# A change to a kernel

A Trainium2 kernel in raw Bass. Each change is traced through the code before it is run; then its result is given, and at the end why.

## The inputs

From the reference program:

~~~python
D_MODEL = 1024
BATCH = 1
SEQ = 256
DEPTH = 2
GRID_W = 64
CTX_LEN = 256
D_INNER = 2 * D_MODEL
SSD_WIDTH = D_INNER // 2
SSD_HEAD_DIM = 64
SSD_HEADS = SSD_WIDTH // SSD_HEAD_DIM
SSD_GROUPS = 2
SSD_STATE = 128
SSD_TAPS = 5
SSD_CHUNK = 128
CONF_WIDTH = D_INNER // 4
CONF_TAPS = 31
SC_WIDTH = D_INNER // 4
SC_TAPS = 3
D_FF = 2816
N_MOD = 9
MACARON_WEIGHT = 0.5
EPS = 1e-6
GN = SSD_GROUPS * SSD_STATE
XBC_WIDTH = SSD_WIDTH + 2 * GN
SSD_IN = XBC_WIDTH + 2 * SSD_HEADS
IN_WIDTH = SSD_IN + SSD_WIDTH + 2 * CONF_WIDTH + 3 * SC_WIDTH
kernel_name = "hybrid_ssd_conformer_shortconv_dit_block"
_drawn_inputs = setup_inputs
def setup_inputs(seed: int = 0) -> dict:
    key = jax.random.key(seed)
    ks = iter(jax.random.split(key, 32))
    nrm = lambda shape, s: jax.random.normal(next(ks), shape, jnp.float32) * s
    L = DEPTH
    dt0 = jnp.exp(jax.random.uniform(next(ks), (L, 2, SSD_HEADS), jnp.float32, np.log(1e-3), np.log(1e-1)))
    return {
        'x': nrm((BATCH, SEQ, D_MODEL), 1.0),
        'c': nrm((BATCH, D_MODEL), 1.0),
        'ctx': nrm((BATCH, CTX_LEN, D_MODEL), 1.0),
        'c_ctx': nrm((D_MODEL,), 1.0),
        'w_mod': nrm((L, D_MODEL, N_MOD * D_MODEL), D_MODEL ** -0.5),
        'b_mod': nrm((L, N_MOD * D_MODEL), 0.02),
        'norm_pre': 1.0 + nrm((L, 3, D_MODEL), 0.05),
        'norm_post': 1.0 + nrm((L, 3, D_MODEL), 0.05),
        'ffn_w_gate': nrm((L, 2, D_MODEL, D_FF), D_MODEL ** -0.5),
        'ffn_w_up': nrm((L, 2, D_MODEL, D_FF), D_MODEL ** -0.5),
        'ffn_w_down': nrm((L, 2, D_FF, D_MODEL), D_FF ** -0.5),
        'w_in': nrm((L, D_MODEL, IN_WIDTH), D_MODEL ** -0.5),
        'ssd_conv_w': nrm((L, SSD_TAPS, XBC_WIDTH), SSD_TAPS ** -0.5),
        'ssd_conv_b': nrm((L, XBC_WIDTH), 0.02),
        'ssd_dt_bias': dt0 + jnp.log(-jnp.expm1(-dt0)),
        'ssd_a_log': jnp.log(jax.random.uniform(next(ks), (L, 2, SSD_HEADS), jnp.float32, 1.0, 16.0)),
        'ssd_d': 1.0 + nrm((L, SSD_HEADS), 0.1),
        'ssd_norm': 1.0 + nrm((L, SSD_WIDTH), 0.05),
        'conf_conv_w': nrm((L, CONF_TAPS, CONF_WIDTH), CONF_TAPS ** -0.5),
        'conf_conv_b': nrm((L, CONF_WIDTH), 0.02),
        'conf_ln_g': 1.0 + nrm((L, CONF_WIDTH), 0.05),
        'conf_ln_b': nrm((L, CONF_WIDTH), 0.02),
        'sc_conv_w': nrm((L, SC_TAPS, SC_WIDTH), SC_TAPS ** -0.5),
        'sc_conv_b': nrm((L, SC_WIDTH), 0.02),
        'w_out': nrm((L, D_INNER, D_MODEL), D_INNER ** -0.5),
    }
def setup_inputs(seed=0):
    import zlib
    import numpy as np
    out = dict(_drawn_inputs(seed))
    spreads = {}
    factors = {'ssd_conv_b': 7.398,
     'ssd_d': 6.263,
     'ssd_norm': 3.129,
     'conf_conv_b': 8.0,
     'conf_ln_g': 5.852,
     'conf_ln_b': 35.163,
     'sc_conv_b': 7.854,
     'ctx': 4.19}
    for name, (base, spread) in spreads.items():
        noise = np.random.default_rng([zlib.crc32(name.encode()), seed]).standard_normal(out[name].shape)
        drawn = base * np.exp(spread * noise) if base else spread * noise
        out[name] = jnp.asarray(drawn.astype(out[name].dtype))
    for name, factor in factors.items():
        out[name] = (out[name] * factor).astype(out[name].dtype)
    return out
~~~

## The kernel

This version passes the check below. Parts that the changes do not touch are left out, as marked.

~~~python
from contextlib import ExitStack
import concourse.bass as bass
from concourse import mybir
F32 = mybir.dt.float32
F32R = mybir.dt.float32r
BF16 = mybir.dt.bfloat16
ALU = mybir.AluOpType
ACT = mybir.ActivationFunctionType
P = 128
CTX = 256
TOK = 512
TT = TOK // P
# ... lines 13 to 17 left out
class Signal:
    def __init__(self, sem):
        self.sem, self.base, self.count = sem, 0, 0
    def inc(self, n=1):
        self.count += n
        return self.sem
    def at(self, k):
        return k + self.base if not isinstance(k, int) or k > 0 else self.base
    def landed(self, k):
        return 16 * k + self.base
    def own(self, but=0):
        return self.count - but
# ... lines 30 to 40 left out
        self.K, self.trips, self.fori = K, end - first, eng.Fori(first, end)
    def __enter__(self):
        self.before = [s.count for s in self.K.signals]
# ... lines 44 to 54 left out
def weight_hi(K, act, panel_k, slot, half, kn, nth):
    act.wait_ge(K.raw_full[slot].sem, K.raw_full[slot].landed(panel_k))
    act.wait_ge(K.half_done.sem, K.half_done.at(nth - 1))
    ins = K.nc.scalar.activation(K.wh[:, half, 0:kn, :], K.raw[:, slot, 0:kn, half * P:half * P + P],
                                              ACT.Copy)
    ins.then_inc(K.hi_done.inc(), 1)
def weight_lo(K, dve, slot, half, kn, nth):
    dve.wait_ge(K.hi_done.sem, K.hi_done.at(nth + 1))
    ins = K.nc.vector.tensor_tensor(K.wl[:, half, 0:kn, :], K.raw[:, slot, 0:kn, half * P:half * P + P],
                                                 r32(K.wh[:, half, 0:kn, :]), ALU.subtract)
    ins.then_inc(K.lo_done.inc(), 1)
def split_ahead_act(K, act):
    act.wait_ge(K.raw_full[0].sem, K.raw_full[0].own())
    act.wait_ge(K.half_done.sem, K.half_done.own())
    for half in range(2):
        ins = K.nc.scalar.activation(K.wh[:, half, :, :], K.raw[:, 0, :, half * P:half * P + P], ACT.Copy)
        ins.then_inc(K.hi_done.inc(), 1)
def split_ahead_dve(K, dve):
    for half in range(2):
        dve.wait_ge(K.hi_done.sem, K.hi_done.own(1 - half))
        ins = K.nc.vector.tensor_tensor(K.wl[:, half, :, :], K.raw[:, 0, :, half * P:half * P + P],
                                        r32(K.wh[:, half, :, :]), ALU.subtract)
        ins.then_inc(K.lo_done.inc(), 1)
def product_half(K, pe, bank, half, kn, xh, xl, tok, first, last, nth, ready=None, after_k=None):
    t0, tn = tok
    pe.wait_ge(K.lo_done.sem, K.lo_done.at(nth + 1))
# ... lines 81 to 86 left out
        ins = K.nc.tensor.matmul(bank[:, 0:tn], K.wl[:, half, k, :], h, start=False, stop=last and k == kn - 1)
# ... lines 88 to 96 left out
    ins = K.nc.scalar.activation(K.mod_split[:, 0], K.raw_mod[:, :, parity * P:parity * P + P], ACT.Copy)
# ... lines 98 to 100 left out
    ins = K.nc.vector.tensor_tensor(K.mod_split[:, 1], K.raw_mod[:, :, parity * P:parity * P + P],
                                                r32(K.mod_split[:, 0]), ALU.subtract)
# ... lines 103 to 109 left out
        ins = K.nc.tensor.matmul(out, cond, split[:, :, k, :], start=k == 0, stop=k == 7)
    ins.then_inc(K.mod_mm.inc(), 1)
def mod_row(K, dve, panel):
# ... lines 113 to 118 left out
    K.nc.vector.tensor_tensor(rows, rows, parts[:, 1], ALU.add).then_inc(K.mod_row.inc(), 1)
# ... lines 120 to 123 left out
        ins = K.nc.tensor.matmul(K.bank[7][:, 2 * t:2 * t + 2], K.rows[:, t * P:t * P + P], K.fold[:, :],
                                 start=True, stop=True)
# ... lines 126 to 129 left out
    ins = K.nc.vector.tensor_tensor(K.mod[:, layer, bass.ds(q, 2), :],
                                                  K.bank[7][:, 0:4].rearrange("p (q s) -> p q s", s=2), bias, ALU.add)
    ins.then_inc(K.mod_evac.inc(), 1)
def stats_pe(K, pe, src, tok, j, n, nth):
    pe.wait_ge(K.sq_ready.sem, K.sq_ready.at(nth + 1))
    for t in range(tok[1] // P):
        ins = K.nc.tensor.matmul(K.bank[5][:, t:t + 1], src[:, t * P:t * P + P], K.ones[:, 0:1],
                                 start=j == 0 and t == 0, stop=j == n - 1, skip_group_check=True)
    ins.then_inc(K.stat_done.inc(), 1)
def rstd_dve(K, dve, tok, width, stats, nth):
    n = tok[1] // P
    dve.wait_ge(K.stat_done.sem, K.stat_done.at(stats))
    ins = K.nc.vector.tensor_scalar(K.ms[:, 0:n], K.bank[5][:, 0:n], 1.0 / width, EPS, ALU.mult, ALU.add)
    ins.then_inc(K.dve_step.inc(), 1)
    dve.wait_ge(K.dve_step.sem, K.dve_step.own())
    K.nc.vector.reciprocal(K.ms[:, 0:n], K.ms[:, 0:n]).then_inc(K.ms_ready.inc(), 1)
    dve.wait_ge(K.rstd_ready.sem, K.rstd_ready.at(nth))
    ins = K.nc.vector.tensor_tensor(
              K.diag[:, 0:n, :], K.ident[:, :].unsqueeze(1).to_broadcast([P, n, P]),
              K.rstd[:, 0:n].unsqueeze(2).to_broadcast([P, n, P]), ALU.mult)
    ins.then_inc(K.diag_ready.inc(), 1)
def rstd_act(K, act, tok, nth):
    n = tok[1] // P
    act.wait_ge(K.ms_ready.sem, K.ms_ready.at(nth))
    K.nc.scalar.activation(K.rstd[:, 0:n], K.ms[:, 0:n], ACT.Sqrt).then_inc(K.rstd_ready.inc(), 1)
def rstd_pe(K, pe, tok, nth):
    n = tok[1]
    pe.wait_ge(K.diag_ready.sem, K.diag_ready.at(nth))
    ins = K.nc.tensor.matmul(K.bank[6][:, 0:n], K.ones[:, :],
                                           K.diag[:, 0:n // P, :].rearrange("p t n -> p (t n)"), start=True, stop=True)
    ins.then_inc(K.rb_ready.inc(), 1)
def next_rms_act(K, act, tok, stats, nth):
    t0, tn = tok
    for j in range(8):
        act.wait_ge(K.res_ready.sem, K.res_ready.at(j + 1))
        act.wait_ge(K.stat_done.sem, K.stat_done.at(stats + j - 1))
        ins = K.nc.scalar.activation(K.sq[:, j % 2, 0:tn], K.res[:, j, t0:t0 + tn], ACT.Square)
        ins.then_inc(K.sq_ready.inc(), 1)
    rstd_act(K, act, tok, nth)
def next_rms_pe(K, pe, tok, stats, nth):
    for j in range(8):
        stats_pe(K, pe, K.sq[:, j % 2, :], tok, j, 8, stats + j)
    rstd_pe(K, pe, tok, nth)
def next_rms_dve(K, dve, tok, stats, nth):
    rstd_dve(K, dve, tok, 1024, stats + 8, nth)
def prenorm_act(K, act, layer, which, tok, un_buf, uh):
    t0, tn = tok
    for j in range(8):
        un = un_buf[:, j % 2, :]
        act.wait_ge(K.un_ready.sem, K.un_ready.at(j + 1))
        for s in range(2):
            if s * CTX >= t0:
                a = s * CTX - t0
# ... lines 183 to 185 left out
        act.wait_ge(K.act_step.sem, K.act_step.own())
        K.nc.scalar.activation(uh[:, j, t0:t0 + tn], un[:, 0:tn], ACT.Copy).then_inc(K.uh_ready.inc(), 1)
def prenorm_dve(K, dve, layer, which, tok, un_buf, uh, ul):
    t0, tn = tok
    nc = K.nc
    def normed(j):
        dve.wait_ge(K.ul_ready.sem, K.ul_ready.own())
        ins = nc.vector.tensor_tensor(un_buf[:, j % 2, 0:tn], K.res[:, j, t0:t0 + tn], K.bank[6][:, 0:tn], ALU.mult)
        ins.then_inc(K.un_ready.inc(), 1)
    scale = K.mod[:, layer, 8 * (3 * which + 1):8 * (3 * which + 2), :]
    nc.vector.tensor_scalar(K.gain[:, :, :], scale, 1.0, None, ALU.add).then_inc(K.dve_step.inc(), 1)
    dve.wait_ge(K.dve_step.sem, K.dve_step.own())
    g = K.par[:, layer, 0, 72 + 8 * which:80 + 8 * which].unsqueeze(2).to_broadcast([P, 8, 2])
    nc.vector.tensor_tensor(K.gain[:, :, :], K.gain[:, :, :], g, ALU.mult).then_inc(K.dve_step.inc(), 1)
    dve.wait_ge(K.dve_step.sem, K.dve_step.own())
    normed(0)
    for j in range(8):
# ... lines 203 to 205 left out
        ins = nc.vector.tensor_tensor(ul[:, j, t0:t0 + tn], un_buf[:, j % 2, 0:tn], r32(uh[:, j, t0:t0 + tn]), ALU.subtract)
        ins.then_inc(K.ul_ready.inc(), 1)
def post_gain_dve(K, dve, layer, which, weight):
    nc = K.nc
    gate = K.mod[:, layer, 8 * (3 * which + 2):8 * (3 * which + 3), :]
    nc.vector.tensor_scalar(K.pgain[:, :, :], gate, weight, None, ALU.mult).then_inc(K.dve_step.inc(), 1)
    dve.wait_ge(K.dve_step.sem, K.dve_step.own())
    g = K.par[:, layer, 0, 96 + 8 * which:104 + 8 * which].unsqueeze(2).to_broadcast([P, 8, 2])
    nc.vector.tensor_tensor(K.pgain[:, :, :], K.pgain[:, :, :], g, ALU.mult).then_inc(K.pgain_ready.inc(), 1)
def post_tile_act(K, act, bank, j, tok, y, stats):
    t0, tn = tok
    if stats + j >= 2:
        act.wait_ge(K.stat_done.sem, K.stat_done.at(stats + j - 1))
    K.nc.scalar.activation(K.sq[:, j % 2, 0:tn], bank[:, 0:tn], ACT.Square).then_inc(K.sq_ready.inc(), 1)
    for s in range(2):
        if s * CTX >= t0:
# ... lines 222 to 240 stand in the diff
        self.K, self.w, self.parts, self.xh, self.xl, self.tok, self.xtok, self.y = K, w, parts, xh, xl, tok, xtok, y
        self.order = order
        self.halves, self.panels, self.stats, self.norms = halves, panels, stats, norms
# ... lines 244 to 253 left out
        K = self.K
# ... lines 255 to 265 left out
    def pe(self, pe, bank_free, before, ready):
        K, n = self.K, 0
        for p, (pair, part) in enumerate(self.order):
            k0 = self.kstart[part]
            for half in range(2):
# ... lines 271 to 284 left out
                if self.last[p] and pair >= 1:
                    stats_pe(K, pe, K.sq[:, half, :], self.tok, j - 2, 8, self.stats + j - 2)
                n += 1
        if self.mods:
            mod_fold(K, pe, (self.mod_h + self.mods) // 2 - 1)
        for j in (6, 7):
# ... lines 291 to 297 stand in the diff
            p, half, h = n // 2, n % 2, self.mod_h + n
            if skip <= n < 2 * self.n_panels:
                weight_hi(K, act, self.panels + p // 2, p % 2, half, self.parts[self.order[p][1]], self.halves + n)
            if n == 0:
# ... lines 302 to 304 left out
            if n >= 2 and self.last[p - 1]:
                j = 2 * self.order[p - 1][0] + half
                act.wait_ge(K.half_done.sem, K.half_done.at(self.halves + n - 1))
                post_tile_act(K, act, K.bank[2 * (j // 2 % 2) + j % 2], j, self.tok, self.y, self.stats)
# ... lines 309 to 315 stand in the diff
            p, half, h = n // 2, n % 2, self.mod_h + n
            if skip <= n < 2 * self.n_panels:
                weight_lo(K, dve, p % 2, half, self.parts[self.order[p][1]], self.halves + n)
            if 1 <= n <= self.mods:
# ... lines 320 to 324 left out
                    self.mod_out(dve, (h - 1) // 2 - 2)
        if self.mods:
            for back in (2, 1):
                self.mod_out(dve, (self.mod_h + self.mods) // 2 - back)
# ... lines 329 to 335 stand in the diff
    nc = K.nc
    ff = which // 2
    w_gate, w_up, w_down = K.w_gate[layer, ff], K.w_up[layer, ff], K.w_down[layer, ff]
    w_mod = K.w_mod[mod_layer] if mod_layer is not None else None
    t0, tn = tok
    FT = K.d_ff // P
    pairs = FT // 2
    with ExitStack() as mem:
# ... lines 344 to 347 left out
        hh = mem.enter_context(nc.sbuf_tensor("hh" + tag, [P, FT, tn], F32R))
        hl = mem.enter_context(nc.sbuf_tensor("hl" + tag, [P, FT, tn], F32R))
# ... lines 350 to 355 left out
        out = OutProduct(K, w_down, (8, 8, FT - 16), [(pair, part) for pair in range(4) for part in range(3)], lambda k: hh[:, k, :], lambda k: hl[:, k, :], tok, (0, tn), y,
                         4 * pairs, pairs, 0, 1, bool(following), mods_down, 4 * pairs if mods_loop else 0, mod_layer,
                         mod_q + (4 * pairs if mods_loop else 0))
        block = mem.enter_context(nc.Block(no_gpsimd_drain=True))
        @block.sync
        def _(sp):
            def next_panels(i, gate, up):
                sp.wait_ge(K.lo_done.sem, K.lo_done.at(4 * i + 2))
                load_panel(K, sp, 0, *gate)
                if mods_loop:
                    load_mod(K, sp, w_mod, mod_q + 4 * i + 2, 2 * i + 1)
                sp.wait_ge(K.lo_done.sem, K.lo_done.at(4 * i + 4))
                load_panel(K, sp, 1, *up)
            if mods_loop:
                load_mod(K, sp, w_mod, mod_q, 0)
            with K.loop(sp, 0, pairs - 1) as i:
                next_panels(i, (panel_src(w_gate, 0, 8, 2 * P * i + 2 * P), 8), (panel_src(w_up, 0, 8, 2 * P * i + 2 * P), 8))
                if mods_loop:
                    load_mod(K, sp, w_mod, mod_q + 4 * i + 4, 2 * i + 2)
            next_panels(pairs - 1, out.src(0), out.src(1))
            out.sp(sp, following)
        @block.tensor
        def _(pe):
            def trip(i, first):
                for half in range(4):
                    if half % 2 == 0:
                        pe.wait_ge((K.silu_done, K.prod_done)[half // 2].sem, (K.silu_done, K.prod_done)[half // 2].at(2 * i))
                    product_half(K, pe, K.bank[half], half % 2, 8, lambda k: uh[:, k, :], lambda k: ul[:, k, :], tok,
                                 True, True, 4 * i + half, (K.ul_ready, 0) if first and half == 0 else None)
                    if mods_loop:
                        mod_mm(K, pe, 4 * i + half, half % 2, 2 * i + half // 2, K.mod_split)
                        if half % 2 and not (first and half == 1):
                            mod_fold(K, pe, 2 * i - 1 + half // 2)
            trip(0, True)
            with K.loop(pe, 1, pairs) as i:
                trip(i, False)
            def bank_free(pair):
# ... lines 393 to 398 stand in the diff
            def hidden_hi(f, at):
                act.wait_ge(K.prod_done.sem, K.prod_done.at(f + 1))
                ins = nc.scalar.activation(hh[:, bass.ds(f, 1), :].rearrange("p a n -> p (a n)"), hf[:, at, 0:tn], ACT.Copy)
                ins.then_inc(K.hh_done.inc(), 1)
            def silu(i, j):
                act.wait_ge(K.half_done.sem, K.half_done.at(4 * i + j + 1))
                act.wait_ge(K.prod_done.sem, K.prod_done.at(2 * i + j - 1))
                nc.scalar.activation(sil[:, j, 0:tn], K.bank[j][:, 0:tn], ACT.Silu).then_inc(K.silu_done.inc(), 1)
# ... lines 407 to 434 left out
        @block.vector
        def _(dve):
# ... lines 437 to 527 left out
def mix_in(K, M, layer, last, following):
# ... lines 529 to 534 left out
    with ExitStack() as mem:
        def sb(name, shape, dt=F32):
            return mem.enter_context(nc.sbuf_tensor(f"{name}_{layer}", shape, dt))
# ... lines 538 to 543 left out
        with ExitStack() as early:
            def sb_early(name, shape, dt=F32):
                return early.enter_context(nc.sbuf_tensor(f"{name}_{layer}", shape, dt))
# ... lines 547 to 571 left out
        block = mem.enter_context(nc.Block(no_gpsimd_drain=True))
# ... lines 573 to 577 left out
        def _(sp):
            src = K.w_in[layer][:, DT0:DT0 + 32].rearrange("(k p) n -> p k n", p=P)
            sp.dma_start(wdt[:, :, :], src).then_inc(K.dtw_in.inc(16), 16)
            for p in range(NH // 2):
                panel = w_in_panel(K, layer, p + 2) if p + 2 < NH // 2 else following[p + 2 - NH // 2]
                sp.wait_ge(K.lo_done.sem, K.lo_done.at(2 * p + 2))
                load_panel(K, sp, p % 2, *panel)
        @block.gpsimd
        def _(pool):
            for pad in (cpad, spc, spx, bpad):
                nc.gpsimd.memset(pad[:], 0.0).then_inc(K.pads_zero.inc(), 1)
            turns = states = 0
            for seq in plan.seqs:
                turns += CHUNKS
                for c, d in plan.states[seq]:
                    pool.wait_ge(K.decay_ready.sem, K.decay_ready.at(1))
                    pool.wait_ge(K.xd_ready.sem, K.xd_ready.at(4 * turns))
                    pool.wait_ge(K.state_mm.sem, K.state_mm.at(states))
                    for g in range(2):
                        heads = slice(GH * g, GH * g + GH)
                        ins = nc.gpsimd.tensor_tensor(xw[:, heads, :], xd[:, c, d, heads, :], bh(dec[:, 2 * seq + c, d, heads], GH), ALU.mult)
                        ins.then_inc(K.xw_ready.inc(), 1)
                    states += 1
        @block.tensor
        def _(pe):
            def scan_steps():
# ... lines 604 to 606 left out
                for seq in plan.seqs:
# ... lines 608 to 638 left out
                    for c in range(CHUNKS):
# ... lines 640 to 667 left out
                        for u in range(8):
# ... lines 669 to 681 left out
                            for i in range(4):
                                h = 4 * (u // 2) + i
                                ins = nc.tensor.matmul(K.bank[4 + g][:, (h - GH * g) * HD:(h - GH * g + 1) * HD], m[:, u % 2, i, :],
                                                       xd[:, c, u % 2, h, :], start=u % 4 == 0 and i == 0, stop=u % 4 >= 2,
                                                       skip_group_check=True)
# ... lines 687 to 737 left out
        def _(act):
# ... lines 739 to 772 left out
            for n in range(NH + 2):
# ... lines 774 to 778 left out
                if n >= 2:
# ... lines 780 to 793 left out
                    elif kind == "xbc":
                        if tile >= 2:
                            act.wait_ge(K.xbc_conv.sem, K.xbc_conv.at(tile - 1))
                        act.wait_ge(K.xbc_out.sem, K.xbc_out.own())
# ... lines 798 to 817 left out
                if n in (LN_SQ, LN_SQ + 1):
                    for t in (0, 1) if n == LN_SQ else (2, 3):
                        act.wait_ge(K.cent_ready.sem, K.cent_ready.at(t + 1))
                        act.wait_ge(K.stat_done.sem, K.stat_done.at(t - 1))
                        ins = nc.scalar.activation(K.sq[:, t % 2, 0:pn], conf[:, t, p0:p0 + pn], ACT.Square)
                        ins.then_inc(K.sq_ready.inc(), 1)
                if SCAN_AT < n <= Z_AT:
                    for _ in range(steps_per_half + (SCAN_LEAD if n == SCAN_AT + 1 else 0)):
                        next(scan, None)
                if n == Z_AT:
# ... lines 828 to 839 stand in the diff
            flat = lambda ap: ap.rearrange("p t d h -> p (t d h)")
            def scan_steps():
                dve.wait_ge(K.xbc_out.sem, K.xbc_out.at(XBC_T))
                turns = states = units = offs = gs = 0
                for seq in plan.seqs:
                    yield
                    for c in range(CHUNKS):
                        dve.wait_ge(K.xs_turned.sem, K.xs_turned.at(turns + 1))
                        for d in range(2):
                            for g in range(2):
                                ins = V.tensor_tensor(
                                    xd[:, c, d, GH * g:GH * g + GH, :], K.bank[4 + g][:, :].rearrange("p (h n) -> p h n", n=HD),
                                    bh(dt[:, 2 * seq + c, d, GH * g:GH * g + GH], GH), ALU.mult)
# ... lines 853 to 855 left out
                    for c, d in plan.states[seq]:
                        prev = plan.prev(seq, c, d)
                        target = mid if (c == 0) == (d == 0) else init
                        if prev:
                            dve.wait_ge(K.decay_ready.sem, K.decay_ready.at(1))
                            dve.wait_ge(K.st_ready.sem, K.st_ready.own())
                            ins = V.tensor_tensor(target[:, d, :, :], state[prev][:, d, :, :], bh(etot[:, 2 * seq + c, d, :], HEADS), ALU.mult)
                            ins.then_inc(K.dve_step.inc(), 1)
                            dve.wait_ge(K.dve_step.sem, K.dve_step.own())
                        dve.wait_ge(K.state_mm.sem, K.state_mm.at(states + 1))
                        for g in range(2):
                            half = target[:, d, GH * g:GH * g + GH, :].rearrange("p h n -> p (h n)")
                            ins = V.tensor_tensor(half, half, K.bank[2 + g][:, :], ALU.add) if prev else V.tensor_copy(half, K.bank[2 + g][:, :])
# ... lines 869 to 873 left out
                    for c in range(CHUNKS):
# ... lines 875 to 882 left out
                        def within(g):
                            y = ytm[:, GH * g:GH * g + GH, :].rearrange("p h n -> p (h n)")
                            dve.wait_ge(K.y_mm.sem, K.y_mm.at(units + 4 * g + 4))
                            dve.wait_ge(K.off_used.sem, K.off_used.own())
                            dve.wait_ge(K.dve_step.sem, K.dve_step.own())
                            V.tensor_tensor(y, y, K.bank[4 + g][:, :], ALU.add).then_inc(K.ytm_ready.inc(), 1)
                        yield
                        for u in range(8):
# ... lines 891 to 897 left out
                            if u // 2 % 2 < len(entering) and u % 2 == 1:
# ... lines 899 to 907 left out
                                if not first:
                                    dve.wait_ge(K.off_used.sem, K.off_used.own())
                                    V.tensor_tensor(y, y, tmp[:, :, :], ALU.add).then_inc(K.dve_step.inc(), 1)
# ... lines 911 to 921 left out
            def taps(tensors, steps, signal=None):
                for k in steps:
                    for i, (out, src, weights, bias) in enumerate(tensors):
                        if k == 0:
                            ins = nc.vector.tensor_scalar(out, src(k), weights(k), bias, ALU.mult, ALU.add)
                        else:
                            dve.wait_ge(K.dve_step.sem, K.dve_step.own(len(tensors) - 1 - (i if signal else 0)))
# ... lines 929 to 940 left out
            def conf_next(n):
                if conv and n > FIRST_VALUE[conv[0][0]] + 2:
                    pair, k = conv.pop(0)
                    if k == 0:
                        dve.wait_ge(K.dve_read.sem, K.dve_read.own())
                    conf_taps(pair, k)
            for n in range(NH + 2):
# ... lines 948 to 954 left out
                if n >= 2:
# ... lines 956 to 959 left out
                    if kind == "value" and tile >= 2:
                        dve.wait_ge(K.conv_done.sem, K.conv_done.own())
                        dve.wait_ge(K.dve_step.sem, K.dve_step.own())
# ... lines 963 to 982 left out
                    elif kind == "sc_b":
                        j, buf = tile, tile % 2
                        dve.wait_ge(K.dve_read.sem, K.dve_read.own())
# ... lines 986 to 989 left out
                        dve.wait_ge(K.dve_step.sem, K.dve_step.own())
# ... lines 991 to 997 left out
                if n == DT_AT + 3:
                    dve.wait_ge(K.dt_out.sem, K.dt_out.own())
                    raw = M.dt[:, :, :].rearrange("p t h -> p (t h)")
                    V.scalar_tensor_tensor(flat(t_abs[:]), raw, -1.0, raw, ALU.mult, ALU.max).then_inc(K.dt_abs.inc(), 1)
                    dve.wait_ge(K.dt_exp.sem, K.dt_exp.at(1))
                    V.tensor_scalar(flat(t_u[:]), flat(t_e[:]), 1.0, None, ALU.add).then_inc(K.dt_u.inc(), 1)
                    dve.wait_ge(K.dt_u.sem, K.dt_u.own())
                    V.tensor_scalar(flat(t_d[:]), flat(t_u[:]), -1.0, None, ALU.add).then_inc(K.dve_step.inc(), 1)
                    dve.wait_ge(K.dve_step.sem, K.dve_step.own())
                    V.tensor_scalar(flat(t_z[:]), flat(t_d[:]), 0.0, None, ALU.is_equal).then_inc(K.dve_step.inc(), 1)
                    dve.wait_ge(K.dve_step.sem, K.dve_step.own())
                    V.tensor_tensor(flat(t_d[:]), flat(t_d[:]), flat(t_z[:]), ALU.add).then_inc(K.dve_step.inc(), 1)
                    dve.wait_ge(K.dve_step.sem, K.dve_step.own())
                    V.reciprocal(flat(t_d[:]), flat(t_d[:])).then_inc(K.dve_step.inc(), 1)
                    dve.wait_ge(K.dve_step.sem, K.dve_step.own())
                    V.tensor_tensor(flat(t_d[:]), flat(t_d[:]), flat(t_e[:]), ALU.mult).then_inc(K.dve_step.inc(), 1)
                    dve.wait_ge(K.dve_step.sem, K.dve_step.own())
                    dve.wait_ge(K.dt_ln.sem, K.dt_ln.at(1))
                    V.tensor_tensor(flat(t_ln[:]), flat(t_ln[:]), flat(t_d[:]), ALU.mult).then_inc(K.dve_step.inc(), 1)
                    dve.wait_ge(K.dve_step.sem, K.dve_step.own())
                    V.tensor_tensor(flat(t_z[:]), flat(t_z[:]), flat(t_e[:]), ALU.mult).then_inc(K.dve_step.inc(), 1)
                    dve.wait_ge(K.dve_step.sem, K.dve_step.own())
                    V.tensor_tensor(flat(t_ln[:]), flat(t_ln[:]), flat(t_z[:]), ALU.add).then_inc(K.dve_step.inc(), 1)
                    dve.wait_ge(K.dve_step.sem, K.dve_step.own())
                    ins = V.scalar_tensor_tensor(flat(dt[:]), raw, 0.0, flat(t_ln[:]), ALU.max, ALU.add)
                    ins.then_inc(K.dve_step.inc(), 1)
                    dve.wait_ge(K.dve_step.sem, K.dve_step.own())
# ... lines 1025 to 1028 left out
                if n == DT_AT + 5:
                    dve.wait_ge(K.cum_ready.sem, K.cum_ready.at(1))
                    V.tensor_copy(flat(cum[:]), K.bank[4][:, 0:P]).then_inc(K.dve_step.inc(), 1)
                    dve.wait_ge(K.dve_step.sem, K.dve_step.own())
                    V.tensor_copy(flat(tot[:]), K.bank[4][:, P:2 * P]).then_inc(K.dve_step.inc(), 1)
                    dve.wait_ge(K.dve_step.sem, K.dve_step.own())
                    V.tensor_scalar(flat(neg[:]), flat(cum[:]), -1.0, None, ALU.mult).then_inc(K.dve_step.inc(), 1)
                    dve.wait_ge(K.dve_step.sem, K.dve_step.own())
# ... lines 1037 to 1059 left out
                if n >= 2 and HALVES[n - 2][0] == "z":
                    tile = HALVES[n - 2][1]
                    dve.wait_ge(K.act_read.sem, K.act_read.at(reads(n - 2, "act")))
                    dve.wait_ge(K.g_ready.sem, K.g_ready.own())
                    y = M.xbc[:, tile, p0:p0 + pn]
                    V.tensor_tensor(y, y, gate[:, tile % 2, 0:pn], ALU.mult).then_inc(K.z_used.inc(), 1)
                if n >= 2 and HALVES[n - 2][0] == "xbc":
# ... lines 1067 to 1069 left out
                    for k in (0, 1, 3, 4):
                        if k:
                            ins.then_inc(K.dve_step.inc(), 1)
                            dve.wait_ge(K.dve_step.sem, K.dve_step.own())
                        ins = nc.vector.scalar_tensor_tensor(view, bpad[:, t % 2, :, k:k + CTX], par[:, 2, 12 * k + t:12 * k + t + 1],
                                                             view, ALU.mult, ALU.add)
                    ins.then_inc(K.xbc_conv.inc(), 1)
            rstd_dve(K, dve, part, GRP_T * P, GRP_T, 1)
            dve.wait_ge(K.rb_ready.sem, K.rb_ready.at(1))
            for t in range(GRP_T):
                ins = nc.vector.tensor_tensor(conf[:, t, p0:p0 + pn], conf[:, t, p0:p0 + pn], K.bank[6][:, 0:pn], ALU.mult)
# ... lines 1081 to 1085 left out
def mix_out(K, M, layer, last, following):
    nc = K.nc
    tok = LATENT if last else FULL
    t0, tn = tok
    with ExitStack() as mem:
        def sb(name, shape, dt=F32):
            return mem.enter_context(nc.sbuf_tensor(f"{name}_{layer}", shape, dt))
# ... lines 1093 to 1096 left out
        block = mem.enter_context(nc.Block(no_gpsimd_drain=True))
        gain = K.par[:, layer, 2, 100:108]
        conv = lambda i: (M.yc if i < GRP_T else M.ys)[:, i % GRP_T, t0:t0 + tn]
        @block.sync
        def _(sp):
            out.sp(sp, following)
        @block.tensor
        def _(pe):
            def norm(n):
                if n in (1, 2):
                    for j in range(4 * n - 4, 4 * n):
                        stats_pe(K, pe, K.sq[:, j % 2, :], tok, j, 8, j)
# ... lines 1109 to 1114 stand in the diff
                nc.scalar.activation(xh[:, 8 + i, t0:t0 + tn], conv(i), ACT.Copy).then_inc(K.xh_ready.inc(), 1)
            for j in range(8):
                act.wait_ge(K.stat_done.sem, K.stat_done.at(j - 1))
                ins = nc.scalar.activation(K.sq[:, j % 2, 0:tn], M.xbc[:, j, t0:t0 + tn], ACT.Square)
                ins.then_inc(K.sq_ready.inc(), 1)
                if j == 3:
                    weight_hi(K, act, 0, 1, 0, 8, 2)
            rstd_act(K, act, tok, 1)
            weight_hi(K, act, 0, 1, 1, 8, 3)
            for j in range(8):
                act.wait_ge(K.yn_ready.sem, K.yn_ready.at(j + 1))
                ins = nc.scalar.activation(xh[:, j, t0:t0 + tn], M.xbc[:, j, t0:t0 + tn], ACT.Copy, scale=gain[:, j:j + 1])
                ins.then_inc(K.xh_ready.inc(), 1)
                if j in (0, 5):
                    weight_hi(K, act, 1, 0, j // 5, 8, 4 + j // 5)
            out.act(act, skip=6)
        @block.vector
        def _(dve):
            def normed(j):
                z = M.xbc[:, j, t0:t0 + tn]
                nc.vector.tensor_tensor(z, z, K.bank[6][:, 0:tn], ALU.mult).then_inc(K.yn_ready.inc(), 1)
            for i in range(8):
                dve.wait_ge(K.xh_ready.sem, K.xh_ready.at(i + 1))
                ins = nc.vector.tensor_tensor(xl[:, 8 + i, t0:t0 + tn], conv(i), r32(xh[:, 8 + i, t0:t0 + tn]), ALU.subtract)
                ins.then_inc(K.xl_ready.inc(), 1)
            post_gain_dve(K, dve, layer, 1, 1.0)
            weight_lo(K, dve, 1, 0, 8, 2)
            rstd_dve(K, dve, tok, 8 * P, 8, 1)
            weight_lo(K, dve, 1, 1, 8, 3)
            dve.wait_ge(K.rb_ready.sem, K.rb_ready.at(1))
            normed(0)
            for j in range(8):
                if j < 7:
                    normed(j + 1)
                if j in (0, 5):
                    weight_lo(K, dve, 0, j // 5, 8, 4 + j // 5)
                dve.wait_ge(K.xh_ready.sem, K.xh_ready.at(9 + j))
                dve.wait_ge(K.yn_ready.sem, K.yn_ready.at(j + 1))
                ins = nc.vector.scalar_tensor_tensor(xl[:, j, t0:t0 + tn], M.xbc[:, j, t0:t0 + tn], gain[:, j:j + 1],
                                                     r32(xh[:, j, t0:t0 + tn]), ALU.mult, ALU.subtract)
                ins.then_inc(K.xl_ready.inc(), 1)
            out.dve(dve, skip=6)
    K.end_phase()
def mixer(K, layer, last, following):
    nc = K.nc
    M = Kern()
    with ExitStack() as mem:
        def sb(name, shape, dt=F32):
            return mem.enter_context(nc.sbuf_tensor(f"{name}_{layer}", shape, dt))
# ... lines 1164 to 1171 left out
    I = K.inputs
# ... lines 1173 to 1188 left out
def opening(K, following):
    nc, I = K.nc, K.inputs
    L = K.layers
    with ExitStack() as mem:
# ... lines 1193 to 1197 left out
        block = mem.enter_context(nc.Block(no_gpsimd_drain=True))
# ... lines 1199 to 1203 left out
        def _(sp):
            sp.dma_start(cr[0:8, :], I["c_ctx"].rearrange("(a p) -> a p", p=P)).then_inc(K.cond_in.inc(16), 16)
            sp.dma_start(cr[8:16, :], I["c"][0].rearrange("(a p) -> a p", p=P)).then_inc(K.cond_in.inc(16), 16)
            for pack, row, src in param_rows(K, 0)[1::2]:
                sp.dma_start(pr[row:row + src.shape[0], pack, :], src).then_inc(K.params_in.inc(16), 16)
            for n in range(2):
                load_panel(K, sp, n, panel_src(K.w_mod[0], 0, 8, 2 * P * n), 8)
            for n in range(6):
                src = panel_src(K.w_mod[0], 0, 8, 2 * P * (n + 2))
                sp.dma_start(stage[:, n, :, :], src).then_inc(K.stage_full[n].inc(16), 16)
            for layer in range(1, L):
                for pack, row, src in param_rows(K, layer):
                    dst = pr[row:row + src.shape[0], layer * PACKS + pack, :]
                    sp.dma_start(dst, src).then_inc(K.params_late.inc(16), 16)
            for layer in range(L):
                row = I["ssd_d"][layer].rearrange("(o h) -> o h", o=1).to_broadcast([P, 16])
                sp.dma_start(K.dload[:, layer, :], row).then_inc(K.small_in.inc(16), 16)
                for src, dst in ((I["ssd_dt_bias"], K.dtb), (I["ssd_a_log"], K.alog)):
                    row = src[layer].rearrange("(o d) h -> o (d h)", o=1).to_broadcast([P, 32])
                    sp.dma_start(dst[:, layer, :], row).then_inc(K.small_in.inc(16), 16)
            for slot, panel in enumerate(following):
                sp.wait_ge(K.mod_lo.sem, K.mod_lo.at(2 + 2 * slot))
                load_panel(K, sp, slot, *panel)
        @block.gpsimd
        def _(pool):
            def select(out, pattern, base, mult, op, fill, after):
                pool.wait_ge(K.const_step.sem, after)
                return nc.gpsimd.affine_select(out=out, in_=out, compare_op=op, fill=fill, base=base,
                                               pattern=pattern, channel_multiplier=mult)
            nc.gpsimd.memset(K.ones[:, :], 1.0).then_inc(K.const_step.inc(), 1)
            nc.gpsimd.memset(K.ident[:, :], 0.0).then_inc(K.const_step.inc(), 1)
            nc.gpsimd.memset(K.tri[:, 0, :], 1.0).then_inc(K.const_step.inc(), 1)
            nc.gpsimd.memset(K.tri[:, 1, :], 1.0).then_inc(K.const_step.inc(), 1)
            nc.gpsimd.memset(K.mask[:, 0, :], 0.0).then_inc(K.const_step.inc(), 1)
            nc.gpsimd.memset(K.mask[:, 1, :], 0.0).then_inc(K.const_step.inc(), 1)
            nc.gpsimd.memset(K.identb[:, :], 0.0).then_inc(K.const_step.inc(), 1)
            nc.gpsimd.memset(K.cond[:, :].bitcast(F32), 0.0).then_inc(K.const_step.inc(), 1)
            nc.gpsimd.memset(K.fold[:, :], 0.0).then_inc(K.const_step.inc(), 1)
            n = K.const_step.count
            line = [[-1, P]]
            select(K.ident[:, :], line, 0, 1, ALU.not_equal, 1.0, n).then_inc(K.const_step.inc(), 1)
            select(K.identb[:, :], line, 0, 1, ALU.not_equal, 1.0, n).then_inc(K.const_step.inc(), 1)
            select(K.fold[:, :], [[-1, 2]], 0, 1, ALU.not_equal, 1.0, n).then_inc(K.const_step.inc(), 1)
            select(K.fold[:, :], [[-1, 2]], -2, 1, ALU.not_equal, 1.0, n + 3).then_inc(K.const_step.inc(), 1)
            for d, (step, mult) in enumerate((([[1, P]], -1), (line, 1))):
                select(K.tri[:, d, :], step, 0, mult, ALU.is_ge, 0.0, n).then_inc(K.const_step.inc(), 1)
                select(K.mask[:, d, :], step, 0, mult, ALU.is_ge, NEG, n).then_inc(K.const_step.inc(), 1)
        @block.tensor
        def _(pe):
            def params(layer):
                for n in range(PACKS):
                    rows = PACK_ROWS[n]
                    at = layer * PACKS + n
                    if layer:
                        pe.wait_ge(K.res_ready.sem, K.res_ready.at(8))
# ... lines 1259 to 1275 left out
            for j in range(8):
                if j >= 4:
                    pe.wait_ge(K.res_ready.sem, K.res_ready.at(j - 3))
# ... lines 1279 to 1290 left out
        def _(act):
# ... lines 1292 to 1312 left out
            act.wait_ge(K.act_step.sem, K.act_step.own())
# ... lines 1314 to 1317 left out
            for j in range(8):
                act.wait_ge(K.turn.sem, K.turn.at(2 + PACKS + j))
                nc.scalar.activation(K.res[:, j, :], K.bank[j % 4][:, :], ACT.Copy).then_inc(K.res_ready.inc(), 1)
            next_rms_act(K, act, FULL, 0, 1)
# ... lines 1322 to 1324 left out
            split_ahead_act(K, act)
        @block.vector
        def _(dve):
# ... lines 1328 to 1332 left out
            for h in range(16):
                if h == 8:
                    next_rms_dve(K, dve, FULL, 0, 1)
# ... lines 1336 to 1352 left out
def closing(K):
    nc = K.nc
    with ExitStack() as mem:
        ot = mem.enter_context(nc.sbuf_tensor("ot", [P, 2, 8 * P], F32))
        block = mem.enter_context(nc.Block(no_gpsimd_drain=True))
        @block.tensor
        def _(pe):
            for t in range(2):
                for g in range(2):
                    for q in range(4):
                        j = 4 * g + q
                        ins = nc.tensor.transpose(K.bank[2 * t + g][:, q * P:q * P + P],
                                                  K.res[:, j, CTX + t * P:CTX + t * P + P], K.ident[:, :])
                    ins.then_inc(K.turn.inc(), 1)
        @block.scalar
        def _(act):
            for n in range(4):
                act.wait_ge(K.turn.sem, K.turn.at(n + 1))
                ins = nc.scalar.activation(ot[:, n // 2, n % 2 * 512:n % 2 * 512 + 512], K.bank[n][:, :], ACT.Copy)
                ins.then_inc(K.turned.inc(), 1)
        @block.sync
        def _(sp):
            for t in range(2):
                sp.wait_ge(K.turned.sem, K.turned.at(2 * t + 2))
                sp.dma_start(K.out[0, t * P:(t + 1) * P, :], ot[:, t, :]).then_inc(K.stored.inc(16), 16)
            sp.wait_ge(K.stored.sem, K.stored.at(32))
    K.end_phase()
def hybrid_block(nc, inputs, out, stop=None):
    K = Kern()
    K.nc, K.inputs, K.out = nc, inputs, out
    K.stop = stop
    K.layers = inputs["w_mod"].shape[0]
    K.d_ff = inputs["ffn_w_gate"].shape[3]
    K.w_mod, K.w_gate, K.w_up, K.w_down = (inputs[n] for n in ("w_mod", "ffn_w_gate", "ffn_w_up", "ffn_w_down"))
    K.w_in, K.w_out = inputs["w_in"], inputs["w_out"]
    assert inputs["w_mod"].shape[1] == 8 * P and K.d_ff % (2 * P) == 0 and 16 * P < K.d_ff <= 24 * P
    L = K.layers
    with ExitStack() as ctx:
        def sb(name, shape, dt=F32):
            return ctx.enter_context(nc.sbuf_tensor(name, shape, dt))
        K.signals = []
        def signal(name):
            K.signals.append(Signal(ctx.enter_context(nc.semaphore(name))))
            return K.signals[-1]
        K.a_exp = signal("a_exp")
        K.act_read = signal("act_read")
        K.act_step = signal("act_step")
        K.b_ready = signal("b_ready")
        K.b_turned = signal("b_turned")
        K.cb_mm = signal("cb_mm")
        K.cb_ready = signal("cb_ready")
        K.cent_ready = signal("cent_ready")
        K.cond_in = signal("cond_in")
        K.cond_ready = signal("cond_ready")
        K.const_step = signal("const_step")
        K.conv_done = signal("conv_done")
        K.cum_read = signal("cum_read")
        K.cum_ready = signal("cum_ready")
        K.decay_ready = signal("decay_ready")
        K.diag_ready = signal("diag_ready")
        K.diff_ready = signal("diff_ready")
        K.dt_abs = signal("dt_abs")
        K.dt_exp = signal("dt_exp")
        K.dt_ln = signal("dt_ln")
        K.dt_out = signal("dt_out")
        K.dt_raw = signal("dt_raw")
        K.dt_ready = signal("dt_ready")
        K.dt_u = signal("dt_u")
        K.dtw_hi = signal("dtw_hi")
        K.dtw_in = signal("dtw_in")
        K.dtw_ready = signal("dtw_ready")
        K.dve_read = signal("dve_read")
        K.dve_step = signal("dve_step")
        K.e_ready = signal("e_ready")
        K.g_ready = signal("g_ready")
        K.half_done = signal("half_done")
        K.hh_done = signal("hh_done")
        K.hi_done = signal("hi_done")
        K.hl_done = signal("hl_done")
        K.ln_ready = signal("ln_ready")
        K.lo_done = signal("lo_done")
        K.m_ready = signal("m_ready")
        K.mean_ready = signal("mean_ready")
        K.mod_evac = signal("mod_evac")
        K.mod_fold = signal("mod_fold")
        K.mod_hi_done = signal("mod_hi_done")
        K.mod_lo = signal("mod_lo")
        K.mod_mm = signal("mod_mm")
        K.mod_row = signal("mod_row")
        K.mod_row_hi = signal("mod_row_hi")
        K.ms_ready = signal("ms_ready")
        K.off_mm = signal("off_mm")
        K.off_used = signal("off_used")
        K.pads_zero = signal("pads_zero")
        K.params_in = signal("params_in")
        K.params_late = signal("params_late")
        K.pgain_ready = signal("pgain_ready")
# ... lines 1450 to 1455 stand in the diff
        K.small_seen = signal("small_seen")
        K.sq_ready = signal("sq_ready")
        K.st_ready = signal("st_ready")
        K.stat_done = signal("stat_done")
        K.state_mm = signal("state_mm")
        K.stored = signal("stored")
        K.turn = signal("turn")
        K.turned = signal("turned")
        K.uh_ready = signal("uh_ready")
        K.ul_ready = signal("ul_ready")
# ... lines 1466 to 1484 left out
        K.res = sb("res", [P, 8, TOK])
# ... lines 1486 to 1539 left out
~~~

## The check

Each version is built for the chip and then run in the instruction-level simulator with its race detector on. The run must end, and the outputs must be finite and agree with the reference within bounds. A version can fail by a data race, a semaphore race, a deadlock, NaN or inf, wrong values, a read of memory that it has not written, or a refusal by the build. The simulator fills memory that was never written with NaN and refuses most reads of bytes that still belong to an earlier tile.

## Change 1, to the kernel above

~~~diff
--- before.py
+++ after.py
@@ -222,19 +222,49 @@
             a = s * CTX - t0
             ins = K.nc.scalar.activation(y[:, j, a:a + CTX], bank[:, a:a + CTX], ACT.Copy, scale=K.pgain[:, j, s:s + 1])
     ins.then_inc(K.y_ready.inc(), 1)
+POOL_TILES = 6
 def residual_dve(K, dve, tok, y, stats, nth):
     t0, tn = tok
     rstd_dve(K, dve, tok, 1024, stats, nth)
     dve.wait_ge(K.y_ready.sem, K.y_ready.at(8))
     dve.wait_ge(K.rb_ready.sem, K.rb_ready.at(nth))
-    for j in range(9):
-        if j < 8:
-            K.nc.vector.tensor_tensor(y[:, j, 0:tn], y[:, j, 0:tn], K.bank[6][:, 0:tn], ALU.mult).then_inc(K.dve_step.inc(), 1)
-        if j > 0:
-            i = j - 1
-            dve.wait_ge(K.dve_step.sem, K.dve_step.own(j < 8))
-            ins = K.nc.vector.tensor_tensor(K.res[:, i, t0:t0 + tn], K.res[:, i, t0:t0 + tn], y[:, i, 0:tn], ALU.add)
-            ins.then_inc(K.res_ready.inc(), 1)
+    for j in range(8):
+        K.nc.vector.tensor_tensor(y[:, j, 0:tn], y[:, j, 0:tn], K.bank[6][:, 0:tn], ALU.mult).then_inc(K.yr_ready.inc(), 1)
+    for j in range(POOL_TILES, 8):
+        dve.wait_ge(K.yr_ready.sem, K.yr_ready.at(j + 1))
+        ins = K.nc.vector.tensor_tensor(K.res[:, j, t0:t0 + tn], K.res[:, j, t0:t0 + tn], y[:, j, 0:tn], ALU.add)
+        ins.then_inc(K.res_tail.inc(), 1)
+def residual_pool(K, pool, tok, y):
+    t0, tn = tok
+    for j in range(POOL_TILES):
+        pool.wait_ge(K.yr_ready.sem, K.yr_ready.at(j + 1))
+        ins = K.nc.gpsimd.tensor_tensor(K.res[:, j, t0:t0 + tn], K.res[:, j, t0:t0 + tn], y[:, j, 0:tn], ALU.add)
+        ins.then_inc(K.res_ready.inc(), 1)
+def residual_rms_act(K, act, tok, y, nth):
+    t0, tn = tok
+    for j in range(8):
+        if j < POOL_TILES:
+            act.wait_ge(K.res_ready.sem, K.res_ready.at(j + 1))
+        else:
+            act.wait_ge(K.res_tail.sem, K.res_tail.at(j + 1 - POOL_TILES))
+        ins = K.nc.scalar.activation(y[:, j, 0:tn], K.res[:, j, t0:t0 + tn], ACT.Square)
+        ins.then_inc(K.square_ready.inc(), 1)
+    rstd_act(K, act, tok, nth)
+def residual_rms_dve(K, dve, tok, y, stats, nth):
+    tn = tok[1]
+    for i in range(4):
+        dve.wait_ge(K.square_ready.sem, K.square_ready.at(2 * i + 2))
+        ins = K.nc.vector.tensor_tensor(y[:, 2 * i, 0:tn], y[:, 2 * i, 0:tn], y[:, 2 * i + 1, 0:tn], ALU.add)
+        ins.then_inc(K.pair_ready.inc(), 1)
+    rstd_dve(K, dve, tok, 1024, stats + 4, nth)
+def residual_rms_pe(K, pe, tok, y, nth):
+    for i in range(4):
+        pe.wait_ge(K.pair_ready.sem, K.pair_ready.at(i + 1))
+        for t in range(tok[1] // P):
+            ins = K.nc.tensor.matmul(K.bank[5][:, t:t + 1], y[:, 2 * i, t * P:t * P + P], K.ones[:, 0:1],
+                                     start=i == 0 and t == 0, stop=i == 3, skip_group_check=True)
+        ins.then_inc(K.stat_done.inc(), 1)
+    rstd_pe(K, pe, tok, nth)
 class OutProduct:
     def __init__(self, K, w, parts, order, xh, xl, tok, xtok, y, halves, panels, stats, norms, norm_follows, mods=0,
                  mod_h=0, mod_layer=0, mod_q=0):
@@ -291,7 +321,7 @@
             stats_pe(K, pe, K.sq[:, j % 2, :], self.tok, j, 8, self.stats + j)
         rstd_pe(K, pe, self.tok, self.norms)
         if self.norm_follows:
-            next_rms_pe(K, pe, self.tok, self.stats + 8, self.norms + 1)
+            residual_rms_pe(K, pe, self.tok, self.y, self.norms + 1)
     def act(self, act, skip=0):
         K = self.K
         for n in range(2 * self.n_panels + 2):
@@ -309,7 +339,7 @@
         rstd_act(K, act, self.tok, self.norms)
         if self.norm_follows:
             split_ahead_act(K, act)
-            next_rms_act(K, act, self.tok, self.stats + 8, self.norms + 1)
+            residual_rms_act(K, act, self.tok, self.y, self.norms + 1)
     def dve(self, dve, skip=0):
         K = self.K
         for n in range(2 * self.n_panels + 2):
@@ -329,7 +359,7 @@
         residual_dve(K, dve, self.tok, self.y, self.stats + 8, self.norms)
         if self.norm_follows:
             split_ahead_dve(K, dve)
-            next_rms_dve(K, dve, self.tok, self.stats + 8, self.norms + 1)
+            residual_rms_dve(K, dve, self.tok, self.y, self.stats + 8, self.norms + 1)
     def mod_out(self, dve, panel):
         mod_out(self.K, dve, self.mod_layer, self.mod_q + 2 * panel - self.mod_h, panel)
 def feed_forward(K, layer, which, tok, mod_layer, mod_q, mods_loop, mods_down, following):
@@ -393,6 +423,9 @@
                 pe.wait_ge((K.silu_done, K.prod_done)[pair].sem, (K.silu_done, K.prod_done)[pair].at(FT))
                 pe.wait_ge(K.hl_done.sem, K.hl_done.at(FT))
             out.pe(pe, bank_free, lambda n: None, {})
+        @block.gpsimd
+        def _(pool):
+            residual_pool(K, pool, tok, y)
         @block.scalar
         def _(act):
             prenorm_act(K, act, layer, which, tok, sil, uh)
@@ -828,12 +861,12 @@
                     for _ in scan:
                         pass
             rstd_act(K, act, part, 1)
+            split_ahead_act(K, act)
             for t in range(GRP_T):
                 act.wait_ge(K.ln_ready.sem, K.ln_ready.at(t + 1))
                 ins = nc.scalar.activation(conf[:, t, p0:p0 + pn], conf[:, t, p0:p0 + pn], ACT.Silu,
                                            scale=par[:, 2, 76 + t:77 + t], bias=par[:, 2, 80 + t:81 + t])
                 ins.then_inc(K.act_step.inc(), 1)
-            split_ahead_act(K, act)
         @block.vector
         def _(dve):
             V = nc.vector
@@ -1109,6 +1142,9 @@
                 elif n == 3:
                     rstd_pe(K, pe, tok, 1)
             out.pe(pe, lambda pair: None, norm, {0: (K.xl_ready, 0), 4: (K.xl_ready, 8)})
+        @block.gpsimd
+        def _(pool):
+            residual_pool(K, pool, tok, y)
         @block.scalar
         def _(act):
             for i in range(8):
@@ -1450,6 +1486,10 @@
         K.prod_done = signal("prod_done")
         K.rb_ready = signal("rb_ready")
         K.res_ready = signal("res_ready")
+        K.res_tail = signal("res_tail")
+        K.yr_ready = signal("yr_ready")
+        K.square_ready = signal("square_ready")
+        K.pair_ready = signal("pair_ready")
         K.rstd_ready = signal("rstd_ready")
         K.silu_done = signal("silu_done")
         K.small_in = signal("small_in")
~~~

### Trace

1. Hunks in order.
- Hunk 1: `residual_dve` multiplies all eight `y` tiles by `K.bank[6]` on new `yr_ready`, adds tiles 6 and 7 into `K.res` on new `res_tail`. New `residual_pool` adds tiles 0..5 on GpSimd (`res_ready`). New `residual_rms_act/dve/pe` square `K.res` into `y` (`square_ready`), add pairs (`pair_ready`), and sum 4 tiles into `K.bank[5]` (`stat_done`).
- Hunks 2 to 4: `OutProduct.pe/act/dve` call the new functions instead of `next_rms_*`; `K.sq` and `sq_ready` drop out there.
- Hunk 5: GpSimd block in `feed_forward`.
- Hunk 6: `split_ahead_act` moves ahead of the four Silu on `conf` in `mix_in` (`K.wh`, `K.raw`, `hi_done`, `act_step`).
- Hunk 7: GpSimd block in `mix_out`.
- Hunk 8: four new semaphores.

2. Counting. `at(k)` is `k + base` for k > 0; `end_phase` is left out, and `base` is read as the count at phase start. The new signals come from `signal(...)`, so they join `K.signals`. Per phase `yr_ready` gets 8, `res_ready` 6, `res_tail` 2, `square_ready` 8, `pair_ready` 4. None is incremented inside `K.loop`. All new waits use `at`, so tracing the GpSimd block before the vector block is harmless. About 85 semaphores against the 256 on the core, of which some are reserved.

3. Multiplies. The waits `y_ready.at(8)` and `rb_ready.at(nth)` stay ahead of them, covering ScalarE's writes of `y` and TensorE's write of `bank[6]`. Multiply j touches only `y[:, j]`. The removed `dve_step` wait ordered multiply i before add i; now tile 6 waits `yr_ready.at(7)`, tile 7 `at(8)`. All increments come from one engine's instructions, whose queue the Trainium skill, page "PSUM — Partial Sum Buffer", states to be strict FIFO, so value j+1 names multiply j.

4. GpSimd adds. Operands `K.res` and `y` contain no bank; `K.res` is SBUF; the allocation of `y` is left out, and the `sb`/`sbuf_tensor` context points to SBUF. j=0 waits `yr_ready.at(1)`, j=3 `at(4)`, j=5 `at(6)`. Do earlier reads of `K.res` in the phase precede the write? `normed(j)` on VectorE reads `res`, then `un_ready` → `uh_ready` → `ul_ready` → TensorE → `y_ready.at(8)` → multiply → `yr_ready`. That chain orders them. The six adds touch disjoint tiles on the same partitions, so no Q7 core reads another's output. Port sharing with VectorE blocks and does not corrupt.

5. Squares into `y`. Square j overwrites `y[:, j]`, which the add read: j=0 waits `res_ready.at(1)`, j=5 `at(6)`, j=6 `res_tail.at(1)`, j=7 `res_tail.at(2)`. Each increment rides on the add that writes `res[:, j]` and reads `y[:, j]`, closing both hazards. `res_ready` has only GpSimd as incrementer in these phases; `opening` keeps its own eight. The dropped `stat_done` wait guarded the reuse of `K.sq`, which is no longer written here.

6. Pair adds and sums. i=0 waits `square_ready.at(2)`, i=3 `at(8)`; TensorE group i waits `pair_ready.at(i + 1)` and reads `y[:, 2i, tP:tP+P]`, within `0:tn`. In `feed_forward` `stats` is 0: eight `stats_pe` groups, then four more, total 12; `residual_rms_dve` receives 8 and waits `stat_done.at(8 + 4)` = 12. In `mix_out` eight more precede, and the printed waits shift by `self.stats` alike; its constructor is left out. Is `bank[5]` rewritten while the earlier `tensor_scalar` reads it? That read is waited on by `dve_step.own()` on VectorE, ahead of the pair adds, so `pair_ready.at(1)` covers it. `start` only at i=0, t=0 clears the bank's bits; columns 1..3 overwrite on first touch and accumulate for i=1..3. Sum over 8 tiles × 128 partitions equals 1024, the width passed. The dtype of `y` is left out.

7. `bank[6]` rewrite. `rstd_pe` waits `diag_ready.at(nth)`, which follows VectorE's waits on `yr_ready.at(8)`; all multiply reads are complete. `ms`, `rstd`, `diag` follow the unchanged chain.

8. Deadlock? VectorE: multiplies, tail adds, `split_ahead_dve` (needs `hi_done`), pair adds (need squares). ScalarE: `rstd_act`, `split_ahead_act` (needs `raw_full[0]`, `half_done`), squares (need GpSimd and the tail adds). The tail adds precede `split_ahead_dve`, GpSimd needs only `yr_ready`. No cycle forms.

9. Phase ends. The blocks carry `no_gpsimd_drain=True`. With `norm_follows`, ScalarE waits `res_ready.at(6)` inside the block, so every GpSimd add is observed before the block ends. In the last `feed_forward`, `bool(following)` can be false, since `closing` loads no panel. Then `residual_rms_act` is skipped and no printed line waits on `res_ready`. `closing` reads `K.res[:, j, CTX + t * P:...]` for j=0..7 with `nc.tensor.transpose` and no wait before it. Before the change VectorE wrote those tiles; now tiles 0..5 come from GpSimd. Timing: eight multiplies and two adds on VectorE finish sooner than six GpSimd adds, each about twice as slow by the Trainium skill, page "GPSIMD Engine Reference". So the adds are still in flight when VectorE ends. The only ordering would lie in the block exit or `end_phase`, both left out; the flag's name says GpSimd is not drained. In the passing code every printed GpSimd increment (`xw_ready`, `pads_zero`, `const_step`) appears meant for a consumer in its own block; here the final `res_ready` increments have none. On the printed lines GpSimd's writes of `res[:, 0:6]` and TensorE's reads in `closing` are unordered. The same adds also read `y`, freed at the `ExitStack` end, where `ot` may be placed.

10. Moved `split_ahead_act`. It keeps its waits `raw_full[0].own()` and `half_done.own()`, both traced in the sync and tensor blocks earlier, so values are unchanged. It touches `wh` and `raw`, the Silu touch `conf`: disjoint. Can it block something it needs? It now precedes Silu; it needs TensorE's halves and the DMA after `lo_done`, all from the `n` loop, before `rstd_act`. `ln_ready` comes from VectorE after `rb_ready`; the place of `split_ahead_dve` in lines 1081 to 1085 is left out, and either position resolves because `hi_done` now arrives earlier. The Silu are now last on ScalarE, which the block exit drains as far as the flag indicates.

11. Weighing. Steps 2 to 8 and 10 close on quoted waits, and no new SBUF is allocated. Step 9 stays open: in the final phase without a following norm, six GpSimd writes of `K.res` have no waiter, the block is declared without GpSimd drain, and `closing` transposes `K.res` at once. This gap exists on every schedule and no earlier fault is found. The forecast is a data race on `K.res` between GpSimd's add and TensorE's transpose; a pass needs `end_phase` to cover GpSimd.

Verdict before the run: it fails with a data race (chance of passing: 30 in 100).

### Result

The version failed with a data race.

~~~text
RaceCondition: Single-core race (core 0)
READ(res) without proper synchronization with prior op WRITE(res) which is Pool instruction #86, but this READ is only synchronized with Pool instructions through #85.
Prior Instruction I-15191 :  PL TensorTensor wait:S[yr_ready]>=41 out=[dt.float32@res_set+256:[[4096, 128], [1, 256]]] in=[dt.float32@res_set+256:[[4096, 128], [1, 256]], dt.float32@y12_set:[[4096, 128], [1, 256]]] op=AluOpType.add  update:S[res_ready]++1
Current Instruction I-15674 :  PE Matmult out=[dt.float32@bank0_set:[[512, 128], [1, 128]]] in=[dt.float32@ident_set:[[128, 128], [1, 128]], dt.float32@res_set+256:[[4096, 128], [1, 128]]] start_tensor_calc=True stop_tensor_calc=True is_transpose=True tile_size=(128, 128) tile_position=(0, 0) 
~~~

## Trying a fix

Step 9 found it: Pool #86, which waits `yr_ready` for 41 (base 40 plus 1), is the last phase's first add, and I-15674 is `closing`'s first transpose. `OutProduct.dve` must observe all six adds when no norm follows; VectorE's own `res` writes already reach `closing`.

~~~diff
--- before.py
+++ after.py
@@ -361,4 +361,6 @@
             split_ahead_dve(K, dve)
             residual_rms_dve(K, dve, self.tok, self.y, self.stats + 8, self.norms + 1)
+        else:
+            dve.wait_ge(K.res_ready.sem, K.res_ready.at(POOL_TILES))
     def mod_out(self, dve, panel):
         mod_out(self.K, dve, self.mod_layer, self.mod_q + 2 * panel - self.mod_h, panel)
~~~

VectorE now waits for the phase's sixth `res_ready` increment before leaving the block, so whatever orders its tail adds before `closing` likely carries the six Pool adds too, including their reads of `y`. GpSimd needs only `yr_ready`, which VectorE has already issued, so no cycle forms. No count or space changes. The remaining risk is that the left-out block exit does not pass on what VectorE observed, or that `closing` hides another fault. Chance of passing: 90 in 100.

The patched version passed the check.

The run confirms that VectorE's wait, carried on to `closing`, orders the six adds; the patched version was not run on a chip. That carrying on was guessed from the left-out block exit or `end_phase`. The patch cures the fault and keeps the whole change. It gives up VectorE leaving the last phase before GpSimd's adds end. An `else` in `OutProduct.act` is another place, not tried.

## Why change 1 failed

The deciding rule is in the Trainium skill, page "Trainium Architecture — The Big Picture": engines synchronise only through semaphores. Before the change VectorE wrote all eight tiles, likely ordered before `closing` by the left-out block exit or `end_phase`, which still covers tiles 6 and 7.

By that page a chip is exposed too: a transpose can read a tile before its add lands (not run).

The trace in hindsight. Step 9 decided it. It rested on left-out lines: the value of `following`, the block exit and `end_phase`. The first run settles that neither the block exit nor `end_phase` alone orders GpSimd's adds; the second shows that `following` is false there, since the added `else` takes effect, and that the exit path suffices once VectorE has observed those adds. Its timing claim, "still in flight when VectorE ends", was an estimate (not run), and the fault needs only the missing order. Its second doubt, `ot` over `y`, is closed in the patched version, because VectorE waits for the adds before its block ends. Steps 2, 4, 6 and 10 also leaned on left-out lines (`base`, allocation and dtype of `y`, constructor, `split_ahead_dve`). What they settle about order holds in the simulator, since the patch adds only one wait, in `OutProduct.dve`. Two counts in step 2 are wrong without touching the fault: the signals named in the printed code, with the four new ones, come to about 94 and not 85, still below the 256 on the core, of which some are reserved; and `square_ready` and `pair_ready` get 8 and 4 only in phases with a following norm, and none in the last.

To carry over. When work moves to GpSimd inside a block declared `no_gpsimd_drain=True`, check on every call path that each later access that conflicts with its reads or writes is ordered after a wait that covers them, including the path where a conditional consumer is skipped and the next block reads the buffer.
